# A change to a kernel

A Trainium2 kernel in raw Bass. Each change is traced through the code before it is run; then its result is given, and at the end why.

## The inputs

From the reference program:

~~~python
D_MODEL = 1024
BATCH = 1
SEQ = 1024
DEPTH = 1
DEC_BATCH = 8
DEC_SEQ = 8
PAST_LEN = 2048
PAGE_SIZE = 128
HEAD_DIM = 64
MLA_HEADS = 8
MLA_Q_RANK = 256
MLA_KV_RANK = 128
MLA_NOPE = 64
MLA_ROPE = 32
MLA_V = 64
DIL_HEADS = 8
DIL_PAIRS = ((128, 1), (512, 4), (2048, 16))
MAX_WINDOW = 2048
D_MIX = MLA_HEADS * MLA_V + DIL_HEADS * HEAD_DIM
IN_COLS = MLA_Q_RANK + MLA_KV_RANK + MLA_ROPE + 3 * DIL_HEADS * HEAD_DIM
D_FF = 2816
CONV_W = 3
ROPE_THETA = 10000.0
EPS = 1e-6
Q_BLOCK = 128
NEG = -1e30
MLA_SCALE = (MLA_NOPE + MLA_ROPE) ** -0.5
DIL_SCALE = HEAD_DIM ** -0.5
kernel_name = "hymba_mla_dilated_swa_convffn_step"
_drawn_inputs = setup_inputs
def setup_inputs(seed: int = 0) -> dict:
    key = jax.random.key(seed)
    ks = jax.random.split(key, 32)
    f32 = jnp.float32
    def nrm(k, shape, scale):
        return jax.random.normal(k, shape, f32) * scale
    def gain(k, shape):
        return 1.0 + 0.05 * jax.random.normal(k, shape, f32)
    n_pages = PAST_LEN // PAGE_SIZE
    n_pool = (DEC_BATCH * n_pages * 5) // 4
    w_buf = min(MAX_WINDOW, PAST_LEN)
    page_table = jax.random.permutation(ks[0], n_pool)[:DEC_BATCH * n_pages].reshape(DEC_BATCH, n_pages).astype(jnp.int32)
    return {
        "x_prompt": nrm(ks[1], (BATCH, SEQ, D_MODEL), 1.0),
        "x_sample": nrm(ks[2], (DEC_BATCH, DEC_SEQ, D_MODEL), 1.0),
        "cache_kv_latent": nrm(ks[3], (DEPTH, n_pool, PAGE_SIZE, MLA_KV_RANK), 1.0),
        "cache_k_rope": nrm(ks[4], (DEPTH, n_pool, PAGE_SIZE, MLA_ROPE), 1.0),
        "state_win_k": nrm(ks[5], (DEPTH, DEC_BATCH, w_buf, DIL_HEADS, HEAD_DIM), 1.0),
        "state_win_v": nrm(ks[6], (DEPTH, DEC_BATCH, w_buf, DIL_HEADS, HEAD_DIM), 1.0),
        "state_ffn_conv": nrm(ks[7], (DEPTH, DEC_BATCH, CONV_W - 1, D_FF), 1.0),
        "page_table": page_table,
        "g_attn": gain(ks[8], (DEPTH, D_MODEL)),
        "w_in": nrm(ks[9], (DEPTH, D_MODEL, IN_COLS), D_MODEL ** -0.5),
        "g_q_a": gain(ks[10], (DEPTH, MLA_Q_RANK)),
        "w_q_b": nrm(ks[11], (DEPTH, MLA_Q_RANK, MLA_HEADS * (MLA_NOPE + MLA_ROPE)), MLA_Q_RANK ** -0.5),
        "g_kv_a": gain(ks[12], (DEPTH, MLA_KV_RANK)),
        "w_uk": nrm(ks[13], (DEPTH, MLA_KV_RANK, MLA_HEADS * MLA_NOPE), MLA_KV_RANK ** -0.5),
        "w_uv": nrm(ks[14], (DEPTH, MLA_KV_RANK, MLA_HEADS * MLA_V), MLA_KV_RANK ** -0.5),
        "w_out": nrm(ks[15], (DEPTH, D_MIX, D_MODEL), D_MIX ** -0.5),
        "g_ffn": gain(ks[16], (DEPTH, D_MODEL)),
        "w_gate": nrm(ks[17], (DEPTH, D_MODEL, D_FF), D_MODEL ** -0.5),
        "w_up": nrm(ks[18], (DEPTH, D_MODEL, D_FF), D_MODEL ** -0.5),
        "conv_w": nrm(ks[19], (DEPTH, CONV_W, D_FF), CONV_W ** -0.5),
        "conv_b": nrm(ks[20], (DEPTH, D_FF), 0.01),
        "w_down": nrm(ks[21], (DEPTH, D_FF, D_MODEL), D_FF ** -0.5),
        "g_final": gain(ks[22], (D_MODEL,)),
    }
def setup_inputs(seed=0):
    import zlib
    import numpy as np
    out = dict(_drawn_inputs(seed))
    spreads = {}
    factors = {'cache_k_rope': 3.695, 'g_q_a': 8.0, 'conv_b': 8.0}
    for name, (base, spread) in spreads.items():
        noise = np.random.default_rng([zlib.crc32(name.encode()), seed]).standard_normal(out[name].shape)
        drawn = base * np.exp(spread * noise) if base else spread * noise
        out[name] = __import__('jax').numpy.asarray(drawn.astype(out[name].dtype))
    for name, factor in factors.items():
        out[name] = (out[name] * factor).astype(out[name].dtype)
    return out
~~~

## The kernel

This version passes the check below. Parts that the changes do not touch are left out, as marked.

~~~python
import concourse.bass as bass
from concourse import mybir
from contextlib import ExitStack
import numpy as np
F32 = mybir.dt.float32
F32R = mybir.dt.float32r
I32 = mybir.dt.int32
ALU = mybir.AluOpType
ACT = mybir.ActivationFunctionType
AX = mybir.AxisListType
P = 128
D_MODEL = 1024
SEQ = 1024
DEC_B = 8
DEC_T = 8
# ... lines 16 to 33 left out
PT = SEQ // P
NT = PT + 1
# ... lines 36 to 54 left out
def shape_tables():
# ... lines 56 to 80 left out
    return {
        "rot": rot, "causal": causal, "dilated": dilated, "window": window,
        "fresh": fresh, "own": own, "ident": np.eye(P, dtype=f),
        "fold": np.tile(np.eye(DEC_T, dtype=f), (P // DEC_T, 1)),
# ... lines 85 to 94 left out
    last = False
# ... lines 96 to 107 left out
def staged(eng, prep, main, count=NT, lead=None):
    turns = (count - 2) // 2
    if lead is None:
        prep(Step.of(0))
        prep(Step.of(1))
# ... lines 113 to 115 left out
    with eng.Fori(0, turns) as it:
        for u in range(2):
# ... lines 118 to 120 left out
            prep(ahead)
            main(here)
    for n in range(2 * turns + 1, count):
        here, ahead = Step.of(n), Step.of(n + 1)
        here.last = n == count - 1
        if not here.last:
            ahead.last = n + 1 == count - 1
            prep(ahead)
        main(here)
def project(nc, sem, io):
    ctx = ExitStack()
    with ctx:
# ... lines 133 to 166 left out
        S = {n: sem(n) for n in (
            "p_const wload0 wload1 wload2 wload3 xload0 xload1 rload0 rload1 w_hi w_lo p_half x_ms x_eps x_rs xn_ok xT_ps xT_hi xT_lo "
            "z0_ps z1_ps z2_ps z3_ps c_ms c_eps c_rs cn_ok cT_ps cT_hi cT_lo kr_a kr_ok d_a dq_ok dk_ok dv_ok "
            "q_ps q_nope q_a q_ok kv_ps k_nope k_rope v_ok "
            "o_c o_kr o_dq o_dk o_dv o_q o_k o_v sink").split()}
# ... lines 172 to 195 left out
        def _(sp):
# ... lines 197 to 214 left out
            def store(t, ap, dst, ready, done, count=1):
                sp.wait_ge(S[ready], t.n * count + count)
# ... lines 217 to 258 left out
            for n in "o_dk o_dv".split():
                sp.wait_ge(S[n], 16 * (PT + DEC_B))
            for n in "o_k o_v".split():
                sp.wait_ge(S[n], 16 * PT)
# ... lines 263 to 284 left out
        def _(act):
# ... lines 286 to 296 left out
            def prep(t):
# ... lines 298 to 340 left out
            def lead():
                square(Step.of(0))
                weights(0, 4)
                prep(Step.of(0))
                weights(4, 8)
                square(Step.of(1))
                prep(Step.of(1))
                weights(8, len(loads))
            staged(act, prep, main, lead=lead)
        @block.vector
        def _(dve):
# ... lines 352 to 362 left out
            def prep(t):
# ... lines 364 to 413 left out
            def lead():
                normalize(Step.of(0))
                weights(0, 4)
                prep(Step.of(0))
                weights(4, 8)
                normalize(Step.of(1))
                prep(Step.of(1))
                weights(8, len(loads))
            staged(dve, prep, main, lead=lead)
        @block.tensor
        def _(pe):
            def prep(t):
# ... lines 426 to 476 left out
            staged(pe, prep, main)
class Ring:
    def __init__(self, nc, sem, ps, tag, count):
        self.banks = [ps(f"{tag}_bank{i}", [P, 512]) for i in range(count)]
        self.S = {n: sem(f"{tag}_{n}") for n in ("bank_ps", "bank_hi", "bank_d", "bank_a")}
# ... lines 482 to 497 left out
    def ready(self, eng, e):
        eng.wait_ge(self.S["bank_ps"], self.use[e] + 1)
        return self.bank(e)
# ... lines 501 to 506 left out
class PromptSide:
    def __init__(self, nc, sem, sb, ps, io, kind, ring):
        self.nc, self.io, self.kind, self.ring = nc, io, kind, ring
# ... lines 510 to 514 left out
        self.qn = sb(t("qn"), [P, PT, 2 * self.d])
        self.kn = sb(t("kn"), [P, PT, 2 * self.d])
        self.vn = sb(t("vn"), [P, PT, 2 * HD])
        self.qh, self.kh, self.kl = (sb(t(n), [P, 2, SEQ], F32R) for n in ("qh", "kh", "kl"))
        self.ql = sb(t("ql"), [P, 2, SEQ], F32R) if kind == 0 else None
        self.vh = [sb(t(f"vh{i}"), [P, PT, 2 * HD], F32R) for i in range(2)]
        self.vl = [sb(t(f"vl{i}"), [P, PT, 2 * HD], F32R) for i in range(2)]
        self.ph, self.pl = (sb(t(n), [P, PT, 2, P], F32R) for n in ("ph", "pl"))
# ... lines 523 to 530 left out
        self.S = {n: sem(t(n)) for n in (
            "table q_in0 q_in1 k_in0 k_in1 v_in k_lo k_ok v_hi v_lo neg_go exp recip norm o_ps o_a o_d o_out0 o_out1 sink").split()}
        self.units = [(s + 2) // 2 for s in range(PT)]
        self.STEPS = PAIRS * PT
# ... lines 535 to 539 left out
    def plan(self):
        E = self.events = []
        def prep(n, what, f):
            for h in self.heads():
                E.append((("prep", n, what, h, f), 0.45))
            if self.kind == 1 and what == 1:
                E.append((("swap", n, f), 0))
        def score(k, c, h):
            E.append((("score", k, h, c), (0.18, 0.12)[self.kind] * self.chunks(k % PT)[c][1] / 128))
        E.append((("load_qk", 0), 0))
        E.append((("load_v", 0), 0))
        prep(0, 0, 0)
        prep(0, 1, 0)
        E.append((("split_v", 0), 0))
        for k in range(2):
            for h in range(2):
                score(k, 0, h)
            E.append((("exp", k), 0))
        E.append((("over", 0), 0))
        for k in range(self.STEPS):
            n, s = divmod(k, PT)
            if k:
                E.append((("out", k - 1), 0))
                if s in (0, 4):
                    E.append((("store", (k - 1) // PT, (k - 1) % PT // 4), 0))
            if k + 1 < self.STEPS:
                E.append((("over", k + 1), 0))
            if s == 0:
                if n:
                    pass
                else:
                    prep(0, 0, 1)
                prep(n, 1, 1)
# ... lines 573 to 576 left out
            if s == 5 and more:
                prep(n + 1, 0, 0)
                E.append((("split_v", n + 1), 0))
            if s == 6 and more:
                prep(n + 1, 1, 0)
            todo = []
            if k + 2 < self.STEPS:
                todo = [(c, h) for c in range(len(self.chunks((k + 2) % PT))) for h in range(2)]
            for u in range(self.units[s]):
                E.append((("turn", k, u), 0.11 * 2 * min(2, s + 1 - 2 * u)))
                if u >= 1 and todo and (u >= 3 or todo[0][0] == 0):
                    score(k + 2, *todo.pop(0))
            while todo:
                score(k + 2, *todo.pop(0))
            if k + 2 < self.STEPS:
                E.append((("exp", k + 2), 0))
            if s == 7 and more:
                prep(n + 1, 0, 1)
            E.append((("value", k), 0.36 * (s + 1)))
# ... lines 596 to 598 left out
        for e, _ in E:
            if e[0] == "prep" and e[2] == 1:
# ... lines 601 to 603 left out
    def bank_use(self, e):
        return {"prep": "hd", "score": "d", "turn": "hd"}.get(e[0])
    def sync(self, sp, e):
        S, io, nc = self.S, self.io, self.nc
        what = e[0]
        if what in ("load_qk", "load_v"):
            n = e[1]
            rows = lambda ap: ap.rearrange("(j p) c -> p j c", p=P)
            c = slice(n * 2 * self.d, (n + 1) * 2 * self.d)
            cv = slice(n * 2 * HD, (n + 1) * 2 * HD)
            q, k, v = self.src
            if what == "load_qk":
                if n:
                    self.ring.ready(sp, ("prep", n - 1, 1, self.heads()[-1], 1))
                for f in range(2):
                    j = slice(4 * f, 4 * f + 4)
                    sp.dma_start(self.qn[:, j], rows(q[0:SEQ])[:, j, c]).then_inc(S[f"q_in{f}"], 16)
                    sp.dma_start(self.kn[:, j], rows(k[0:SEQ])[:, j, c]).then_inc(S[f"k_in{f}"], 16)
                    if n == 0 and f == 0:
                        t = io["causal"][:, SEQ - 640:SEQ] if self.kind == 0 else io["dilated"]
                        sp.dma_start(self.table[:], t).then_inc(S["table"], 16)
            else:
                if n:
                    sp.wait_ge(S["v_lo"], n)
                sp.dma_start(self.vn[:], rows(v[0:SEQ])[:, :, cv]).then_inc(S["v_in"], 16)
        elif what == "store":
            n, f = e[1], e[2]
            sp.wait_ge(S["o_a"], n * PT + 4 * f + 4)
            sp.wait_ge(S["o_d"], n * PT + 4 * f + 4)
            sp.dma_start(io["s_o"][self.row0 + n, :, f * 512:(f + 1) * 512], self.ot[:, f * 512:(f + 1) * 512])\
                .then_inc(S[f"o_out{f}"], 16)
    def sync_end(self, sp):
        for f in range(2):
            sp.wait_ge(self.S[f"o_out{f}"], 16 * PAIRS)
    def gpsimd(self, pool, e):
        S, nc = self.S, self.nc
        if e[0] == "over":
            k = e[1]
            s = k % PT
            w = (s + 1) * P
            pool.wait_ge(S["recip"], k + 1)
            for h in range(2):
                p = self.pr[:, k % 2, h, 0:w]
                nc.gpsimd.tensor_scalar(p, p, self.rden[:, k % 2, h:h + 1], 1.0, ALU.mult, ALU.mult)\
                    .then_inc(S["norm"], 1)
        elif e[0] == "split_v":
            n = e[1]
            pool.wait_ge(S["v_in"], 16 * n + 16)
            if n >= 2:
                pool.wait_ge(S["o_ps"], (n - 1) * PT)
            vh, vl = self.vh[n % 2], self.vl[n % 2]
            nc.gpsimd.tensor_scalar(vh[:], self.vn[:], 1.0, 1.0, ALU.mult, ALU.mult).then_inc(S["v_hi"], 1)
            pool.wait_ge(S["v_hi"], n + 1)
            nc.gpsimd.tensor_tensor(vl[:], self.vn[:], vh[:].bitcast(F32), ALU.subtract).then_inc(S["v_lo"], 1)
    def scalar(self, act, e):
        S, R, nc = self.S, self.ring.S, self.nc
        if e[0] == "prep":
            _, n, what, h, f = e
            cols = slice(f * 512, f * 512 + 512)
            hi, bank = (self.qh, self.kh)[what], self.ring.ready(act, e)
            if self.kind == 0:
                nc.scalar.copy(hi[0:QK, h, cols], bank[0:QK]).then_inc(R["bank_hi"], 1)
            else:
                for j in range(2):
                    src = bank[j * HD:(j + 1) * HD]
                    if what == 1:
                        nc.scalar.copy(self.kl[HD:P, j, cols], src).then_inc(S["sink"], 1)
                    nc.scalar.copy(hi[0:HD, j, cols], src).then_inc((S["sink"], R["bank_hi"])[j], 1)
        elif e[0] == "swap":
            _, n, f = e
            cols = slice(f * 512, f * 512 + 512)
            self.ring.done(act, ("prep", n, 1, 0, f))
            nc.scalar.copy(self.kl[0:HD, :, cols], self.kh[HD:P, :, cols]).then_inc(S["k_ok"], 1)
        elif e[0] == "exp":
            k = e[1]
            s = k % PT
            w, last = (s + 1) * P, len(self.chunks(s)) - 1
            for h in range(2):
                self.ring.done(act, ("score", k, h, last))
                p = self.pr[:, k % 2, h, 0:w]
                nc.scalar.activation(p, p, ACT.Exp, bias=self.nm[:, k % 2, last, h:h + 1], scale=-1.0,
                                     accum_out=self.den[:, k % 2, h:h + 1]).then_inc(S["exp"], 1)
        elif e[0] == "turn":
            _, k, u = e
            m = min(2, k % PT + 1 - 2 * u)
            bank = self.ring.ready(act, e)
            if u == 0 and k:
                act.wait_ge(S["o_ps"], k)
            nc.scalar.copy(self.ph[:, 2 * u:2 * u + m], self.turned(bank, m)).then_inc(R["bank_hi"], 1)
        elif e[0] == "out":
            k = e[1]
            n, s = divmod(k, PT)
            act.wait_ge(S["o_ps"], k + 1)
            if s % 4 == 0 and n:
                act.wait_ge(S[f"o_out{s // 4}"], 16 * n)
            nc.scalar.copy(self.ot[0:HD, s * P:(s + 1) * P], self.o_bank[0:HD, 0, :]).then_inc(S["o_a"], 1)
    def vector(self, dve, e):
        S, R, nc = self.S, self.ring.S, self.nc
        if e[0] == "prep":
            _, n, what, h, f = e
            cols = slice(f * 512, f * 512 + 512)
            hi, lo, bank = (self.qh, self.kh)[what], (self.ql, self.kl)[what], self.ring.hi(dve, e)
            if self.kind == 0:
                nc.vector.tensor_tensor(lo[0:QK, h, cols], bank[0:QK], hi[0:QK, h, cols].bitcast(F32),
                                        ALU.subtract).then_inc(R["bank_d"], 1)
                return
            for j in range(2):
                nc.vector.tensor_tensor(hi[HD:P, j, cols], bank[j * HD:(j + 1) * HD],
                                        hi[0:HD, j, cols].bitcast(F32), ALU.subtract)\
                    .then_inc((S["k_lo"], R["bank_d"])[j], 1)
        elif e[0] == "score":
            _, k, h, c = e
            s = k % PT
            c0, w = self.chunks(s)[c]
            bank = self.ring.ready(dve, e)
            if k < 2:
                dve.wait_ge(S["table"], 16)
            else:
                b = k - 2
                u = min((c0 + w + 2 * P - 1) // (2 * P), self.units[b % PT])
                self.ring.ready(dve, ("turn", b, u - 1))
# ... lines 725 to 729 left out
            if c:
                self.ring.done(dve, ("score", k, h, 0))
# ... lines 732 to 736 left out
        elif e[0] == "over":
            k = e[1]
            dve.wait_ge(S["exp"], 2 * k + 2)
            nc.vector.reciprocal(self.rden[:, k % 2, :], self.den[:, k % 2, :]).then_inc(S["recip"], 1)
        elif e[0] == "turn":
            _, k, u = e
            m = min(2, k % PT + 1 - 2 * u)
            nc.vector.tensor_tensor(self.pl[:, 2 * u:2 * u + m], self.turned(self.ring.hi(dve, e), m),
                                    self.ph[:, 2 * u:2 * u + m].bitcast(F32), ALU.subtract).then_inc(R["bank_d"], 1)
        elif e[0] == "out":
            k = e[1]
            n, s = divmod(k, PT)
# ... lines 749 to 752 left out
    def tensor(self, pe, e):
        S, R, nc = self.S, self.ring.S, self.nc
        if e[0] == "prep":
            _, n, what, h, f = e
            pe.wait_ge(S[("q_in0", "q_in1", "k_in0", "k_in1")[2 * what + f]], 16 * n + 16)
            src, bank = (self.qn, self.kn)[what], self.ring.take(pe, e)
# ... lines 759 to 765 left out
        elif e[0] == "score":
            _, k, h, c = e
            n, s = divmod(k, PT)
# ... lines 769 to 772 left out
            if s % 4 == 0 and h == 0 and c == 0:
                for what in range(2):
                    self.ring.done(pe, ("prep", n, what, self.heads()[-1], s // 4))
                if self.kind == 1:
                    pe.wait_ge(S["k_ok"], self.k_units["prep", n, 1, 0, s // 4])
# ... lines 778 to 784 left out
        elif e[0] == "turn":
# ... lines 786 to 789 left out
            for i in range(min(2, k % PT + 1 - 2 * u)):
# ... lines 791 to 794 left out
        elif e[0] == "value":
            k = e[1]
            n, s = divmod(k, PT)
# ... lines 798 to 803 left out
            for u in range(self.units[s]):
                self.ring.done(pe, ("turn", k, u))
# ... lines 806 to 810 left out
class LatentSide:
    def __init__(self, nc, sem, sb, ps, io, prompt):
        self.nc, self.io = nc, io
        self.ring, self.ident, self.zero, self.zero_in = prompt.ring, prompt.ident, prompt.table, prompt.S["table"]
# ... lines 815 to 831 left out
        self.fold = sb("m_fold", [P, NS])
# ... lines 833 to 844 left out
        self.S = {n: sem("m_" + n) for n in (
            "pages const q_in w_in new_in c_new0 c_new1 c_new2 qn_ok q3_h q3_l w_h w_l rw3_h rw3_l pre_h "
            "r3_h r3_l c_hi cs neg_go turn_go exp recip stored").split()}
# ... lines 848 to 854 left out
    def plan(self):
        B = DEC_B
        E = self.events = []
        early = self.early = [("setup",), ("load", 0, 0), ("load", 0, 1), ("load", 0, 2), ("load", 0, 3), ("pre_uk",), ("pre_qn",), ("pre_qr",), ("pre_new",),
                              ("pre_lat", 0), ("pre_lat", 1), ("rows", 0)]
        early += [("load", 1, i) for i in range(4)]
        for g in range(4 * B + 6):
# ... lines 862 to 866 left out
            if b < B:
                E.append((("cT", g), 0.45))
            if 1 <= g <= 4 * B:
                E.append((("s", g - 1), 0.95))
            if h == 0 and 1 <= b <= B:
                E.append((("exp", b - 1), 0))
# ... lines 873 to 878 left out
            if h == 0 and b < B:
                E.append((("s_new", b), 0.4))
            if h == 1 and 2 <= b <= B + 1:
                E.append((("fold", b - 2), 0.9))
# ... lines 883 to 888 left out
        E.append((("final",), 2.0))
    def bank_use(self, e):
        if e[0] in ("pre_qr", "rT", "o", "final"):
            return "a"
        if e[0] in ("s", "s_new"):
            return "d"
        if e[0] in ("pre_uk", "pre_qn", "pre_new", "pre_lat", "cT", "fold", "p", "p_new"):
# ... lines 896 to 898 left out
    def sync(self, sp, e):
        S, io = self.S, self.io
        if e[0] == "setup":
# ... lines 902 to 907 left out
            for i in range(2):
                sp.dma_start(self.fresh[i * NS:(i + 1) * NS, :], io["fresh"]).then_inc(S["const"], 16)
                sp.dma_start(self.fold[i * NS:(i + 1) * NS, :], io["ident"][0:NS, 0:NS]).then_inc(S["const"], 16)
            sp.wait_ge(S["pages"], 16)
        elif e[0] == "load":
# ... lines 913 to 915 left out
            if b == 2 and h == 0:
# ... lines 917 to 919 left out
                self.ring.ready(sp, ("pre_uk",))
            if b >= 3:
                self.ring.ready(sp, ("cT", 4 * (b - 3) + 3))
# ... lines 923 to 933 left out
        elif e[0] == "final":
# ... lines 935 to 938 left out
    def gpsimd(self, pool, e):
        S, nc = self.S, self.nc
        if e[0] == "rows":
            g = e[1]
            b, h = divmod(g, 4)
            r3, r = self.r3[g % 2], self.r[b % 2][:, 4 * h:4 * h + 4, :]
            pool.wait_ge(S[f"r_in{b % 2}{h}"], 64 * (b // 2) + 64)
            if g >= 2:
                self.ring.ready(pool, ("rT", g - 2))
            nc.gpsimd.tensor_scalar(r3[:, :, 0:ROPE], r, 1.0, 1.0, ALU.mult, ALU.mult).then_inc(S["r3_h"], 1)
            nc.gpsimd.tensor_scalar(r3[:, :, 2 * ROPE:], r, 1.0, 1.0, ALU.mult, ALU.mult).then_inc(S["r3_h"], 1)
            pool.wait_ge(S["r3_h"], 2 * g + 2)
            nc.gpsimd.tensor_tensor(r3[:, :, ROPE:2 * ROPE], r, r3[:, :, 0:ROPE].bitcast(F32), ALU.subtract)\
                .then_inc(S["r3_l"], 1)
        elif e[0] == "c_split":
            _, b, i = e
            if i == 0:
                if b:
                    self.ring.ready(pool, ("o", b - 1))
                else:
                    self.ring.ready(pool, ("pre_lat", 1))
            for h in ((0, 1), (1, 2), (3,))[i]:
                pool.wait_ge(S[f"c_in{b % 3}{h}"], 64 * (b // 3) + 64)
            if i == 2:
                pool.wait_ge(S[f"c_new{b % 3}"], 16 * (b // 3) + 16)
            parts = ([(P, 0, 6)], [(P, 6, 12)], [(P, 12, 16), (DEC_T, 16, 17)])[i]
            for n, j0, j1 in parts:
                c, hl = self.c[b % 3][0:n, j0:j1, :], self.c_hl[0:n, j0:j1, :]
                nc.gpsimd.tensor_scalar(hl[:, :, 0:P], c, 1.0, 1.0, ALU.mult, ALU.mult).then_inc(S["c_hi"], 1)
            pool.wait_ge(S["c_hi"], 4 * b + (1, 2, 4)[i])
            for n, j0, j1 in parts:
                c, hl = self.c[b % 3][0:n, j0:j1, :], self.c_hl[0:n, j0:j1, :]
                last = nc.gpsimd.tensor_tensor(hl[:, :, P:], c, hl[:, :, 0:P].bitcast(F32), ALU.subtract)
                if j1 != PAGES:
                    last.then_inc(S["cs"], 1)
    def scalar(self, act, e):
        S, R, nc = self.S, self.ring.S, self.nc
        k = e[0]
        bank = self.ring.ready(act, e) if self.bank_use(e) in ("a", "hd") else None
        if k == "setup":
            act.wait_ge(S["q_in"], 32)
            nc.scalar.copy(self.qn.rearrange("p (h c) -> p h c", h=HEADS), self.q[:, :, 0:NOPE]).then_inc(S["qn_ok"], 1)
            nc.scalar.copy(self.q3[:, :, 0:ROPE], self.q[:, :, NOPE:]).then_inc(S["q3_h"], 1)
            nc.scalar.copy(self.q3[:, :, ROPE:2 * ROPE], self.q[:, :, NOPE:]).then_inc(S["q3_h"], 1)
            act.wait_ge(S["new_in"], 32)
            nc.scalar.copy(self.rw3[:, 0:ROPE], self.rw[:]).then_inc(S["rw3_h"], 1)
            nc.scalar.copy(self.rw3[:, 2 * ROPE:], self.rw[:]).then_inc(S["rw3_h"], 1)
            act.wait_ge(S["w_in"], 16)
            nc.scalar.copy(self.wuv_h[:], self.wuv).then_inc(S["w_h"], 1)
        elif k == "pre_uk":
            nc.scalar.copy(self.ukT_h, bank[:].rearrange("p (i n) -> p i n", i=PAIRS)).then_inc(R["bank_hi"], 1)
        elif k == "pre_qn":
            nc.scalar.copy(self.qnT_h, bank[:, 0:PAIRS * NS].rearrange("p (i n) -> p i n", i=PAIRS)).then_inc(R["bank_hi"], 1)
        elif k == "pre_qr":
            nc.scalar.copy(self.q_r[:].rearrange("p b (h t) -> p b h t", h=HEADS),
                           bank[0:3 * ROPE].rearrange("p (h b t) -> p b h t", h=HEADS, b=DEC_B)).then_inc(R["bank_a"], 1)
        elif k == "pre_new":
            nc.scalar.copy(self.rwT[:], bank[0:3 * ROPE, P:P + NS]).then_inc(S["pre_h"], 1)
            nc.scalar.copy(self.cwT_h[:], bank[:, 0:NS]).then_inc(R["bank_hi"], 1)
        elif k == "pre_lat":
            i = e[1]
            nc.scalar.copy(self.mine(self.q_h, i), self.latent(bank)).then_inc(R["bank_hi"], 1)
        elif k == "cT":
            g = e[1]
            nc.scalar.copy(self.cT_h[g % 2][:], bank[:]).then_inc(R["bank_hi"], 1)
        elif k == "rT":
            g = e[1]
            nc.scalar.copy(self.rT[g % 2][:], bank[0:3 * ROPE]).then_inc(R["bank_a"], 1)
        elif k == "exp":
            b = e[1]
            self.ring.done(act, ("s", 4 * b + 3))
            p = self.pr[self.half(b), :]
            nc.scalar.activation(p, p, ACT.Exp, bias=self.st[self.half(b), 4:5], scale=-1.0,
                                 accum_out=self.st[self.half(b), 6:7]).then_inc(S["exp"], 1)
        elif k == "p":
            _, b, i = e
            if b:
                self.ring.ready(act, ("o", b - 1))
            nc.scalar.copy(self.pT[:, 8 * i:8 * i + 8, 0:NS], bank[:].rearrange("p (j n) -> p j n", j=8))\
                .then_inc(R["bank_hi"], 1)
        elif k == "p_new":
            nc.scalar.copy(self.pT[0:DEC_T, PAGES, 0:NS], bank[0:DEC_T, 0:NS]).then_inc(R["bank_hi"], 1)
        elif k == "o":
            b = e[1]
            act.wait_ge(S["recip"], 2 * b + 2)
            if b:
                self.ring.ready(act, ("fold", b - 1))
            nc.scalar.activation(self.oe[:], bank[:, 0:2 * P], ACT.Copy, scale=self.st[:, 7:8]).then_inc(R["bank_a"], 1)
        elif k == "fold":
            b = e[1]
            nc.scalar.copy(self.ol_h[:, :, b * DEC_T:(b + 1) * DEC_T],
                           bank[:, 0:NS].rearrange("p (h t) -> p h t", h=HEADS)).then_inc(R["bank_hi"], 1)
        elif k == "final":
            o = bank[:].rearrange("p (i e n) -> p i e n", i=PAIRS, e=2)
            nc.scalar.copy(self.oT[0:HD], o[0:HD, :, 0]).then_inc(S["pre_h"], 1)
            nc.scalar.copy(self.oT[HD:P], o[HD:P, :, 1]).then_inc(R["bank_a"], 1)
    def mine(self, t, i):
        return t[:].rearrange("p b (i e t) -> p e b i t", i=PAIRS, e=2)[:, i]
    def latent(self, bank):
        return bank[:, 0:PAIRS * NS].rearrange("p (i b t) -> p b i t", i=PAIRS, b=DEC_B)
    def vector(self, dve, e):
        S, R, nc = self.S, self.ring.S, self.nc
        sub = lambda out, a, b: nc.vector.tensor_tensor(out, a, b.bitcast(F32), ALU.subtract)
        k = e[0]
        if k == "setup":
            dve.wait_ge(S["q3_h"], 2)
            sub(self.q3[:, :, 2 * ROPE:], self.q[:, :, NOPE:], self.q3[:, :, 0:ROPE]).then_inc(S["q3_l"], 1)
            dve.wait_ge(S["rw3_h"], 2)
            sub(self.rw3[:, ROPE:2 * ROPE], self.rw[:], self.rw3[:, 0:ROPE]).then_inc(S["rw3_l"], 1)
            dve.wait_ge(S["w_h"], 1)
            sub(self.wuv_l[:], self.wuv, self.wuv_h[:]).then_inc(S["w_l"], 1)
        elif k == "pre_uk":
            bank = self.ring.hi(dve, e)
            sub(self.ukT_l, bank[:].rearrange("p (i n) -> p i n", i=PAIRS), self.ukT_h).then_inc(R["bank_d"], 1)
        elif k == "pre_qn":
            bank = self.ring.hi(dve, e)
            sub(self.qnT_l, bank[:, 0:PAIRS * NS].rearrange("p (i n) -> p i n", i=PAIRS), self.qnT_h).then_inc(R["bank_d"], 1)
        elif k == "pre_new":
            bank = self.ring.hi(dve, e)
            sub(self.cwT_l[:], bank[:, 0:NS], self.cwT_h[:]).then_inc(R["bank_d"], 1)
        elif k == "pre_lat":
            i = e[1]
            bank = self.ring.hi(dve, e)
            sub(self.mine(self.q_l, i), self.latent(bank), self.mine(self.q_h, i)).then_inc(R["bank_d"], 1)
        elif k == "cT":
            g = e[1]
            bank = self.ring.hi(dve, e)
            sub(self.cT_l[g % 2][:], bank[:], self.cT_h[g % 2][:]).then_inc(R["bank_d"], 1)
        elif k in ("s", "s_new"):
            b, h = divmod(e[1], 4) if k == "s" else (e[1], 4)
            rows = self.half(b)
            bank = self.ring.ready(dve, e)
# ... lines 1071 to 1074 left out
            if e == ("s_new", 0):
                dve.wait_ge(S["const"], 64)
                dve.wait_ge(self.zero_in, 16)
            if b >= 2:
                self.ring.ready(dve, ("p_new", b - 2))
                self.ring.ready(dve, ("p", b - 2, 1))
            low, at = HUGE, 0
            if k == "s":
                self.ring.done(dve, ("s", e[1] - 1) if h else ("s_new", b))
# ... lines 1084 to 1087 left out
        elif k == "p":
            _, b, i = e
            if i == 0:
                dve.wait_ge(S["exp"], b + 1)
# ... lines 1092 to 1101 left out
        elif k == "fold":
# ... lines 1103 to 1107 left out
    def tensor(self, pe, e):
        S, R, nc = self.S, self.ring.S, self.nc
# ... lines 1110 to 1115 left out
        if k == "pre_uk":
# ... lines 1117 to 1126 left out
        elif k == "pre_qr":
# ... lines 1128 to 1138 left out
        elif k == "pre_lat":
            j = e[1]
            self.ring.done(pe, ("pre_uk",))
# ... lines 1142 to 1148 left out
        elif k == "cT":
# ... lines 1150 to 1162 left out
        elif k in ("s", "s_new"):
# ... lines 1164 to 1167 left out
            if k == "s":
                i = e[1] % 2
                self.ring.done(pe, ("cT", e[1]))
# ... lines 1171 to 1173 left out
            else:
                if b == 0:
                    self.ring.done(pe, ("pre_new",))
                    self.ring.done(pe, ("pre_qr",))
                    self.ring.done(pe, ("pre_lat", 1))
                    self.ring.done(pe, ("pre_lat", 0))
                t = slice(b * DEC_T, (b + 1) * DEC_T)
                x, xl, y, out = self.cwT_h[:, t], self.cwT_l[:, t], self.rwT[:, t], bank[:, 0:DEC_T]
                product(out, ((qh, x), (qh, xl), (ql, x), (qr, y))).then_inc(R["bank_ps"], 1)
        elif k in ("p", "p_new"):
            b = e[1]
            rows = self.half(b)
            one = self.ident[rows, rows]
            pe.wait_ge(S["exp"], b + 1)
            pe.sem_inc(S["turn_go"])
            if k == "p":
                for j in range(8):
                    at = (8 * e[2] + j) * P
                    last = nc.tensor.transpose(bank[:, j * NS:(j + 1) * NS], self.pr[rows, at:at + P], one)
                last.then_inc(R["bank_ps"], 1)
            else:
                nc.tensor.transpose(bank[0:DEC_T, 0:NS], self.pr[rows, PAST:PAST + DEC_T], one).then_inc(R["bank_ps"], 1)
        elif k == "o":
            b = e[1]
            pe.wait_ge(S["cs"], 3 * b + 3)
            self.ring.done(pe, ("p", b, 1))
            self.ring.done(pe, ("p_new", b))
            terms = [(self.pT[:, j, :], self.c_hl[:, j, :]) for j in range(PAGES)]
            terms += [(self.pT[0:DEC_T, PAGES, :], self.c_hl[0:DEC_T, PAGES, :])]
            product(bank[:, 0:2 * P], terms).then_inc(R["bank_ps"], 1)
        elif k == "fold":
            b = e[1]
            self.ring.done(pe, ("o", b))
            if b == 0:
                pe.wait_ge(S["const"], 64)
            product(bank[:, 0:NS], [(self.oe[:, i * P:(i + 1) * P], self.fold[:]) for i in range(2)])\
                .then_inc(R["bank_ps"], 1)
        elif k == "final":
            self.ring.done(pe, ("fold", DEC_B - 1))
            pe.wait_ge(S["w_l"], 1)
            for h in range(HEADS):
                cols = slice(h // 2 * P, h // 2 * P + P)
                last = product(bank[:, h * NS:(h + 1) * NS], ((self.wuv_h[:, cols], self.ol_h[:, h]),
                                                                (self.wuv_h[:, cols], self.ol_l[:, h]),
                                                                (self.wuv_l[:, cols], self.ol_h[:, h])))
            last.then_inc(R["bank_ps"], 1)
def weave(sides, spans):
    timed = []
    for i, (side, (a, b)) in enumerate(zip(sides, spans)):
        for n, e in enumerate(side.early if i else ()):
            timed.append((0.005 + 0.002 * n, i, e))
        total, t = sum(w for _, w in side.events), 0
        for e, w in side.events:
            timed.append((a + (b - a) * t / total, i, e))
            t += w
    return [(i, e) for _, i, e in sorted(timed, key=lambda x: x[0])]
def turns_of(order, later):
# ... lines 1231 to 1238 stand in the diff
        ps = lambda n, s: ctx.enter_context(nc.psum_tensor(n, s, F32))
        ring = Ring(nc, sem, ps, "a", 7)
        prompt = PromptSide(nc, sem, sb, ps, io, 0, ring)
        sample = LatentSide(nc, sem, sb, ps, io, prompt)
        sides = (prompt, sample)
        turns = turns_of(weave(sides, ((0, 1), (0.09, 0.97))), LATENT_LATER)
        ring.plan(turns, sides)
        block = ctx.enter_context(nc.Block())
        @block.sync
        def _(sp):
            for i, e in turns["sync"]:
                sides[i].sync(sp, e)
            for side in sides:
                side.sync_end(sp)
        @block.gpsimd
        def _(pool):
            for i, e in turns["gpsimd"]:
                sides[i].gpsimd(pool, e)
        @block.scalar
        def _(act):
            for i, e in turns["scalar"]:
                sides[i].scalar(act, e)
        @block.vector
        def _(dve):
            for i, e in turns["vector"]:
                sides[i].vector(dve, e)
        @block.tensor
        def _(pe):
            for i, e in turns["tensor"]:
                sides[i].tensor(pe, e)
class WindowSide:
    def __init__(self, nc, sem, sb, ps, io, prompt):
        self.nc, self.io = nc, io
        self.ring, self.ident = prompt.ring, prompt.ident
        self.window = sb("w_window", [P, WIN_KEYS])
        self.own = sb("w_own", [P, HW])
        self.fold = sb("w_fold", [P, DEC_T])
        self.qT_h, self.qT_l = sb("w_qth", [P, PAIRS, NS], F32R), sb("w_qtl", [P, PAIRS, NS], F32R)
        self.qb_h, self.qb_l = ([sb(f"w_qb{n}{i}", [P, i * NS + PAIRS * STEP], F32R) for i in range(2)] for n in "hl")
        self.k = [sb(f"w_k{i}", [P, 4, HW]) for i in range(3)]
        self.v = [sb(f"w_v{i}", [P, 4, HW]) for i in range(2)]
        self.v_h = [sb(f"w_vh{i}", [P, 4, HW], F32R) for i in range(2)]
        self.v_l = [sb(f"w_vl{i}", [P, 4, HW], F32R) for i in range(2)]
        self.kT_h = [sb(f"w_kth{i}", [P, 512], F32R) for i in range(2)]
        self.kT_l = [sb(f"w_ktl{i}", [P, 512], F32R) for i in range(2)]
        self.pr = sb("w_p", [P, WIN_KEYS])
        self.pT = sb("w_pt", [P, 12, 2 * NS], F32R)
        self.o = sb("w_o", [P, HW])
        self.q = self.o[0:NS, :]
        self.oT = sb("w_ot", [P, PAIRS, NS])
        self.st = sb("w_st", [P, 6])
        self.SC, self.O = (ps(f"w_{n}_ps", [P, 512]) for n in "so")
        self.S = {n: sem("w_" + n) for n in (
            "const q_in k_in0 k_in1 k_in2 k_new0 k_new1 k_new2 v_in0 v_in1 v_new0 v_new1 pads neg_go turn_go "
            "qb s_ps s_free exp recip v_hi v_ok o_ps o_ok stored").split()}
        self.plan()
    KEYS = ((96, 96, 96, 96), (96 + DEC_T, 96, 96, 96), (P, P, P, P))
    AT = (0, 384, 776)
    def plan(self):
        B = DEC_B
        E = self.events = []
        self.early = [("setup",)] + [("load_k", m) for m in range(3)] + [("pre",), ("load_v", 0), ("load_v", 1), ("q_block", 0), ("q_block", 1)]
        for g in range(12 * B + 14):
            b, j = divmod(g, 12)
            if b < B:
                E.append((("k_turn", g), 0.5))
            if 1 <= g <= 12 * B:
                E.append((("score", g - 1), 0.56))
                if j % 4 == 0:
# ... lines 1308 to 1310 left out
                    if j == 0:
                        E.append((("exp", b - 1), 0))
                        if b + 1 < B:
                            E.append((("q_block", b + 1), 0))
# ... lines 1315 to 1317 left out
            if j % 4 == 1 and 0 <= m < 3 * B:
                E.append((("v_split", m), 0))
                if m + 2 < 3 * B:
                    E.append((("load_v", m + 2), 0))
            if j % 4 == 0 and 1 <= m <= 3 * B:
                E.append((("value", (m - 1) // 3, (m - 1) % 3), 2.0))
            if j == 1 and 2 <= b:
                E.append((("fold", b - 2), 0.9))
        E.append((("final",), 0))
    def bank_use(self, e):
        return {"pre": "hd", "k_turn": "hd", "p_turn": "hd", "fold": "a"}.get(e[0])
# ... lines 1329 to 1340 left out
    def sync(self, sp, e):
        S, io = self.S, self.io
        if e[0] == "setup":
            sp.dma_start(self.q[:], io["s_dq"][SEQ:TOK, :]).then_inc(S["q_in"], 16)
        elif e[0] == "pre":
            for i in range(2):
                sp.dma_start(self.window[i * NS:(i + 1) * NS, :], io["window"]).then_inc(S["const"], 16)
                sp.dma_start(self.own[i * NS:(i + 1) * NS, :], io["own"]).then_inc(S["const"], 16)
            sp.dma_start(self.fold[:], io["fold"]).then_inc(S["const"], 16)
        elif e[0] == "load_k":
            m = e[1]
            if m >= 3:
                self.ring.ready(sp, ("k_turn", 4 * (m - 3) + 3))
            self.rows(sp, self.k[m % 3], "state_win_k", "s_win_k", m, f"k_in{m % 3}", f"k_new{m % 3}")
        elif e[0] == "load_v":
            m = e[1]
            if m >= 2:
                sp.wait_ge(S["v_ok"], m - 1)
            self.rows(sp, self.v[m % 2], "state_win_v", "s_win_v", m, f"v_in{m % 2}", f"v_new{m % 2}")
        elif e[0] == "final":
            self.ring.done(sp, ("fold", DEC_B - 1))
            sp.dma_start(io["s_o"].rearrange("k p t -> p k t")[:, PAIRS:, SEQ:TOK], self.oT[:]).then_inc(S["stored"], 16)
    def sync_end(self, sp):
        sp.wait_ge(self.S["stored"], 16)
    def gpsimd(self, pool, e):
        S, nc = self.S, self.nc
        if e[0] == "setup":
            for a in (*self.qb_h, *self.qb_l):
                nc.gpsimd.memset(a[:].bitcast(F32), 0.0).then_inc(S["pads"], 1)
        elif e[0] == "v_split":
            m = e[1]
            b, u = divmod(m, 3)
            pool.wait_ge(S[f"v_in{m % 2}"], 16 * (m // 2) + 16)
            if u == 1:
                pool.wait_ge(S[f"v_new{m % 2}"], 16 * len([x for x in range(m + 1) if x % 3 == 1 and x % 2 == m % 2]))
            if m >= 2:
                pool.wait_ge(S["o_ps"], m - 1)
            v, hi, lo = self.v[m % 2], self.v_h[m % 2], self.v_l[m % 2]
            parts = ([(FAR_ROWS, 0, 4)], [(FAR_ROWS + DEC_T, 0, 1), (FAR_ROWS, 1, 4)], [(P, 0, 4)])[u]
            for n, t0, t1 in parts:
                nc.gpsimd.tensor_scalar(hi[0:n, t0:t1], v[0:n, t0:t1], 1.0, 1.0, ALU.mult, ALU.mult).then_inc(S["v_hi"], 1)
            pool.wait_ge(S["v_hi"], m + 1 + (m + 2) // 3)
            for n, t0, t1 in parts:
                last = nc.gpsimd.tensor_tensor(lo[0:n, t0:t1], v[0:n, t0:t1], hi[0:n, t0:t1].bitcast(F32), ALU.subtract)
            last.then_inc(S["v_ok"], 1)
    def scalar(self, act, e):
        S, R, nc = self.S, self.ring.S, self.nc
        bank = self.ring.ready(act, e) if self.bank_use(e) else None
        if e[0] == "pre":
            nc.scalar.copy(self.qT_h[:], bank[:, 0:PAIRS * NS].rearrange("p (i n) -> p i n", i=PAIRS)).then_inc(R["bank_hi"], 1)
        elif e[0] == "q_block":
            b = e[1]
            if b == 0:
                act.wait_ge(S["pads"], 4)
                self.ring.done(act, ("pre",))
            if b >= 2:
                act.wait_ge(S["s_ps"], 12 * (b - 1))
            for qb, qT in ((self.qb_h[b % 2], self.qT_h), (self.qb_l[b % 2], self.qT_l)):
                block = qb[:, b % 2 * NS:].rearrange("p (i n) -> p i n", i=PAIRS)
                for i in range(2):
                    r = slice(i * HD, (i + 1) * HD)
                    nc.scalar.copy(block[r, :, i * DEC_T:(i + 1) * DEC_T],
                                   qT[r, :, b * DEC_T:(b + 1) * DEC_T].bitcast(F32)).then_inc(S["qb"], 1)
        elif e[0] == "k_turn":
            g = e[1]
            w = sum(self.KEYS[g % 12 // 4])
            nc.scalar.copy(self.kT_h[g % 2][:, 0:w], bank[:, 0:w]).then_inc(R["bank_hi"], 1)
        elif e[0] == "exp":
            b = e[1]
            rows = self.half(b)
            act.wait_ge(S["s_free"], 3 * b + 3)
            nc.scalar.activation(self.pr[rows, :], self.pr[rows, :], ACT.Exp, bias=self.st[rows, 2:3], scale=-1.0,
                                 accum_out=self.st[rows, 4:5]).then_inc(S["exp"], 1)
        elif e[0] == "p_turn":
            _, b, i = e
            if b:
                act.wait_ge(S["o_ps"], 3 * b)
            t, n, r = ((slice(0, 8), 8, FAR_ROWS + DEC_T), (slice(8, 12), 4, P))[i]
            nc.scalar.copy(self.pT[0:r, t, 0:NS], bank[0:r, 0:n * NS].rearrange("p (j n) -> p j n", j=n))\
                .then_inc(R["bank_hi"], 1)
        elif e[0] == "fold":
            b = e[1]
            nc.scalar.copy(self.oT[:, :, b * DEC_T:(b + 1) * DEC_T],
                           bank[:, 0:PAIRS * DEC_T].rearrange("p (i t) -> p i t", i=PAIRS)).then_inc(R["bank_a"], 1)
    def vector(self, dve, e):
        S, R, nc = self.S, self.ring.S, self.nc
        sub = lambda out, a, b: nc.vector.tensor_tensor(out, a, b.bitcast(F32), ALU.subtract)
        if e[0] == "pre":
            bank = self.ring.hi(dve, e)
            sub(self.qT_l[:], bank[:, 0:PAIRS * NS].rearrange("p (i n) -> p i n", i=PAIRS), self.qT_h[:])\
                .then_inc(R["bank_d"], 1)
        elif e[0] == "k_turn":
            g = e[1]
            w = sum(self.KEYS[g % 12 // 4])
            bank = self.ring.hi(dve, e)
            sub(self.kT_l[g % 2][:, 0:w], bank[:, 0:w], self.kT_h[g % 2][:, 0:w]).then_inc(R["bank_d"], 1)
        elif e[0] == "score":
            g = e[1]
            b, j = divmod(g, 12)
            if j % 4 != 3:
                return
            u, rows = j // 4, self.half(b)
            w = sum(self.KEYS[u])
            cols = slice(self.AT[u], self.AT[u] + w)
            dve.wait_ge(S["s_ps"], g + 1)
            if g == 3:
                dve.wait_ge(S["const"], 80)
            if b >= 2:
                self.ring.ready(dve, ("p_turn", b - 2, 1))
            low = HUGE
            if u:
                dve.wait_ge(S["s_free"], 3 * b + u)
                low = self.st[rows, u - 1:u]
            dve.sem_inc(S["neg_go"])
            nc.vector.tensor_tensor_reduce(
                out=self.pr[rows, cols], in0=self.SC[rows, 0:w], in1=self.window[rows, cols], scale=-DIL_SCALE,
                scalar=low, op0=ALU.add, op1=ALU.min, accum_out=self.st[rows, u:u + 1]).then_inc(S["s_free"], 1)
        elif e[0] == "p_turn":
            _, b, i = e
            if i == 0:
                dve.wait_ge(S["exp"], b + 1)
                if b:
                    dve.wait_ge(S["o_ok"], b)
                for h in range(2):
                    nc.vector.reciprocal(self.st[h * NS:(h + 1) * NS, 5:6], self.st[self.half(b), 4:5]).then_inc(S["recip"], 1)
# ... lines 1466 to 1469 left out
        elif e[0] == "value":
# ... lines 1471 to 1475 left out
            self.ring.ready(dve, ("fold", b - 1) if b else ("pre",))
            nc.vector.scalar_tensor_tensor(self.o[:], self.O[:], self.st[:, 5:6], self.own[:], ALU.mult, ALU.mult)\
                .then_inc(S["o_ok"], 1)
    def tensor(self, pe, e):
        S, R, nc = self.S, self.ring.S, self.nc
        bank = self.ring.take(pe, e) if self.bank_use(e) else None
        if e[0] == "pre":
# ... lines 1483 to 1487 left out
        elif e[0] == "k_turn":
# ... lines 1489 to 1500 left out
        elif e[0] == "score":
# ... lines 1502 to 1509 left out
            self.ring.done(pe, ("k_turn", g))
# ... lines 1511 to 1515 left out
            last.then_inc(S["s_ps"], 1)
        elif e[0] == "p_turn":
            _, b, i = e
            rows = self.half(b)
            pe.wait_ge(S["exp"], b + 1)
# ... lines 1521 to 1527 left out
        elif e[0] == "value":
# ... lines 1529 to 1540 left out
        elif e[0] == "fold":
            b = e[1]
            pe.wait_ge(S["o_ok"], b + 1)
            for i in range(PAIRS):
                last = nc.tensor.matmul(bank[:, i * DEC_T:(i + 1) * DEC_T], self.o[:, i * P:(i + 1) * P], self.fold[:],
                                        start=True, stop=True)
            last.then_inc(R["bank_ps"], 1)
def dilated_attention(nc, sem, io):
    with ExitStack() as ctx:
        sb = lambda n, s, d=F32: ctx.enter_context(nc.sbuf_tensor(n, s, d))
        ps = lambda n, s: ctx.enter_context(nc.psum_tensor(n, s, F32))
        ring = Ring(nc, sem, ps, "l", 5)
# ... lines 1553 to 1555 left out
        turns = turns_of(weave(sides, ((0, 1), (0.04, 0.97))), DILATED_LATER)
# ... lines 1557 to 1580 left out
def output_projection(nc, sem, io):
    acc, hT_h, hT_l = io["acc"], io["hT_h"], io["hT_l"]
    ctx = ExitStack()
    with ctx:
# ... lines 1585 to 1599 left out
        S = {n: sem("o_" + n) for n in (
            "const x_in w_in0 w_in1 w_in2 w_in3 w_in4 w_in5 w_in6 w_in7 t_in w_hi w_lo t_hi t_lo m_ps h_ok ms eps rs hn_ok x_ps x_hi x_lo c_half pad").split()}
# ... lines 1602 to 1604 left out
        def _(sp):
# ... lines 1606 to 1614 left out
            sp.dma_start(acc[0:NS, PT, :], io["x_sample"]).then_inc(S["x_in"], 16)
            load(Step.of(1), slice(P, 2 * P), P)
            sp.wait_ge(S["w_lo"], KC)
            sp.dma_start(acc[:, 0:PT, :], io["x_prompt"].rearrange("(t p) d -> p t d", p=P)).then_inc(S["x_in"], 16)
            with sp.Fori(2, PT) as n:
                load(Step(n, None, None), bass.ds(n * P, P), P)
            load(Step.of(PT), slice(SEQ, TOK), NS)
# ... lines 1622 to 1662 left out
        def _(dve):
            nc.vector.memset(acc[NS:P, PT, :], 0.0).then_inc(S["pad"], 1)
# ... lines 1665 to 1697 left out
        def _(pe):
            def prep(t):
# ... lines 1700 to 1719 left out
            staged(pe, prep, main)
def gated_mlp(nc, sem, io):
# ... lines 1722 to 1729 left out
    with ctx:
# ... lines 1731 to 1754 left out
        S = {n: sem("f_" + n) for n in (
            "const rows g_in u_in d_in g_hi u_hi d_hi g_lo u_lo d_lo g_ps u_ps d_ps coef_ps coef copied gx_ok tap1 conv "
            "conv_s1 conv_s silu mul_s mul a_hi a_lo d_add pad c_half ms eps rs y_ok out out0 out1 last_ps last_ev sink").split()}
# ... lines 1758 to 1767 left out
        def _(sp):
# ... lines 1769 to 1794 left out
            def tail(i):
                for t in range(NT):
                    sp.wait_ge(S["y_ok"], t + 1)
                    dst, n = (io["y_prompt"][t * P:(t + 1) * P, :], P) if t < PT else (io["y_sample"], NS)
# ... lines 1799 to 2105 left out
~~~

## The check

Each version is built for the chip and then run in the instruction-level simulator with its race detector on. The run must end, and the outputs must be finite and agree with the reference within bounds. A version can fail by a data race, a semaphore race, a deadlock, NaN or inf, wrong values, a read of memory that it has not written, or a refusal by the build. The simulator fills memory that was never written with NaN and refuses most reads of bytes that still belong to an earlier tile. The race detector takes semaphore waits and drains, with what follows from them, as order. Queue order serves between TensorE's matmuls and transposes, except in the row-tile case below; on another engine it does not order a compute instruction's write after an earlier compute instruction's read, whatever the distance. It also counts as data races, when nothing orders them, two engines on one PSUM bank and 32-partition quadrant, reads included; two matmuls from different row tiles of one tiling mode into one bank and quadrant; and two Pool instructions in which different Q7 cores both read or both write the same 16 partitions, the cores being counted from each operand's start partition. A wait on an engine's compute instruction covers its earlier compute instructions. Most reads of SBUF or PSUM bytes last written under another tensor's name are refused, padding included.

## Change 1, to the kernel above

~~~diff
--- before.py
+++ after.py
@@ -1231,8 +1231,22 @@
     return {eng: [x for _, x in sorted(((n + later.get(eng, {}).get((x[0], x[1][0]), 0), x) for n, x in enumerate(order)),
                                        key=lambda at: at[0])]
             for eng in ("sync", "gpsimd", "scalar", "vector", "tensor")}
-LATENT_LATER = {}
-DILATED_LATER = {}
+LATENT_LATER = {
+    "gpsimd": {(0, "over"): 8, (0, "split_v"): 11},
+    "scalar": {(0, "exp"): 1, (0, "out"): 4, (0, "prep"): -1, (0, "turn"): -2, (1, "cT"): 2, (1, "exp"): 5,
+        (1, "final"): 8, (1, "p"): -1, (1, "pre_qr"): 8, (1, "pre_uk"): -3, (1, "setup"): 5},
+    "vector": {(0, "out"): -1, (0, "prep"): 1, (0, "score"): -1, (1, "cT"): 4, (1, "fold"): 3, (1, "p"): 1,
+        (1, "s"): 2, (1, "s_new"): 1, (1, "setup"): 9},
+    "tensor": {(0, "prep"): -1, (0, "turn"): -2, (1, "cT"): 2, (1, "final"): 5, (1, "fold"): 1, (1, "o"): -1,
+        (1, "p"): 3},
+}
+DILATED_LATER = {
+    "gpsimd": {(1, "v_split"): -15},
+    "scalar": {(0, "exp"): 3, (0, "out"): 4, (0, "prep"): -3, (0, "swap"): 5, (1, "exp"): 3, (1, "fold"): 2,
+        (1, "k_turn"): -1, (1, "q_block"): -4},
+    "vector": {(0, "over"): -3, (0, "score"): -1, (1, "pre"): 3, (1, "score"): 1, (1, "value"): 2},
+    "tensor": {(0, "prep"): -5, (0, "turn"): -2, (0, "value"): 2, (1, "k_turn"): -1, (1, "score"): 1},
+}
 def latent_attention(nc, sem, io):
     with ExitStack() as ctx:
         sb = lambda n, s, d=F32: ctx.enter_context(nc.sbuf_tensor(n, s, d))
~~~

### Trace

1. The diff, by hunk. One hunk only. `LATENT_LATER` goes from empty to offsets for gpsimd, scalar, vector and tensor. `DILATED_LATER` does the same with other numbers. Each offset is added to an event's position in the woven order, per engine, side and kind. No buffer, bank count, semaphore name or shape changes. What moves is the order of existing events on each queue; `ring.plan(turns, sides)` now receives unequal orders.

2. What the sort guarantees. The key is `n + later...get((x[0], x[1][0]), 0)`, and Python's sort is stable. All events of one side and kind get one offset, so they keep their mutual order. Semaphores that count one kind (`exp`, `norm`, `recip`, `o_ps`, `v_ok`, `s_ps`) keep their counts. Sync has no entry and is unchanged.

3. Do counters shared between kinds break? `bank_ps` is raised on PE, `bank_hi` and `bank_a` on Scalar, `bank_d` on Vector, each from one engine. Their thresholds come from `ring.plan`, which is given the per-engine orders; its body is among the lines left out. `pre_h` is raised by `pre_new` and `final`, both Scalar, and offset +8 on `final` leaves it last. `neg_go` and `turn_go` are only raised in the printed lines.

4. Latent start: does Vector's late `setup` (+9) fall behind something that needs it? PE's `pre_new` plausibly needs `rw3_l`, which Vector raises in `setup`. The prompt weight is roughly 150, so 0.005 corresponds to about 0.75. Taking setup as position 0, the weave is about: prep 1, load 2, prep and load 3-4, load 5, split_v 6, score 7, load 8, score 9, exp 10, score 11, pre_uk 12, score 13, pre_qn 14, pre_qr 15, exp, over, over, prep, pre_new 20. Vector's setup lands at 9 and `pre_new` stays at 20, so setup still leads. Vector's setup waits on Scalar's setup, at 5.

5. Scalar at the same start: `pre_uk` moves to 9, still behind setup at 5, and `pre_qn` at 14 follows setup, which raises `qn_ok`. `pre_qr` moves to 23, after `pre_new` at 20. Its bank is held longer; the ring has 7 banks, and the next PE takes after 15 are prep, pre_new, prep, pre_lat 0, pre_lat 1 and so on, so the seventh lies beyond 23. No circle appears.

6. Latent pool: `over` +8 can fall behind `c_split`, which waits on `("o", b - 1)`. Could PE need that `over` before reaching `o`? `over` k+1 stands a step ahead of turn k+1. The shortest step puts turn, two scores, exp, value, out and over between them, with latent events woven in, about 11 or more positions where `c_split` events stand. An `over` pushed past `c_split` stood at most 8 before it, so its turn, even at -2, comes after `c_split`'s place and after `o`. `split_v` at +11 is issued at s == 5 for the next pair, whose first value is several steps away.

7. Dilated: PE `prep` at -5. Does it pass a score that still reads the old K? `prep(n + 1, 1, 0)` at s == 6 lets Scalar overwrite `kh` columns 0:512. Counting back from its position r: over r-1, out r-2, value r-3, exp r-4, last score of the old pair r-5 at latest (nearer lines 573 to 576 can only push it further back). The key r-5 ties, and the stable sort leaves the score first. PE's queue serves between TensorE instructions, and Scalar's write waits on that prep's `bank_ps`. It closes, exactly. The Q half at s == 5 overwrites columns read by rows 0 to 3, scored long before.

8. Dilated: `swap` at +5 reads `kh[HD:P]`. The next Vector write there is `prep(n + 1, 1, f)`, which waits on Scalar's `bank_hi` of that prep. Scalar issues it at least six steps later for f = 0, so the swap is earlier on Scalar, and a wait on an engine covers its earlier instructions. PE scores wait on `k_ok`.

9. Dilated: Vector `over` at -3 against Scalar `exp` at +3. Let the last score of k+2 be at q: exp q+1, value q+2, out q+3, over q+4. Vector has score at q-1 and over at q+1, so the producer leads. Scalar has exp at q+4 and turn(k+1, 0) at about q+5. That turn waits `o_ps` for value(k), on PE at q+4, behind PE's turn at q+3. Value(k) waits Vector's turns of step k, all of them before `over` on Vector. No circle: Scalar's turn stands behind exp, and PE's value leads to Vector turns already issued.

10. Does `out` at +4 trap the next value? Taking out(k) at x, the shortest following step puts out(k+1) at x+7 and turn(k+2, 0) at x+9, moved to x+7 in the latent order. Out(k) is at x+4, so Scalar frees the accumulator before a turn that waits for value(k+1).

11. Are the double buffers still protected? `pr`, written by score k, still waits turn(k-2) on PE, which follows the pool's normalisation and the exp; `den` and `rden` inherit that. `ph` waits `o_ps`. These waits are in the events and moved with them.

12. Dilated: `v_split` at -15. It waits `v_in`, `v_new` and `o_ps` at m-1, so the overwrite of `v_h` stays ordered wherever it is issued. As a hang: value(m-2) stands five groups before v_split(m), usually over 20 positions. In the tail groups are sparse; values of weight 2.0 leave perhaps 7 positions, so v_split(23) may precede value(21) by about 8. An `over` trapped there serves a turn a whole step later, which PE reaches after value(21). `load_v` m+2 still follows `v_ok`.

13. Window `q_block` at -4: with k_turn g at position p, q_block lands about p or later, and k_turn(g) at p-1, k_turn(g-1) earlier. Its `s_ps` wait needs score(g-1), which needs k_turn(g-1), already issued on Scalar. Latent `p` at -1 against exp at +5: the placing of `p` is among lines 883 to 888, left out; no printed line shows `p` overtaking exp.

14. Weighing. Waits travel with events, order inside a kind is kept, and no circle was found. The riskiest new access is Scalar's overwrite of `kh` behind PE prep at -5, closed by the stable tie at r-5 and the `bank_ps` wait. The residual risk is a circle in unseen placements or ring arithmetic. The forecast is a pass.

Verdict before the run: it passes the check (chance of passing: 78 in 100).

### Result

The version failed with a data race.

~~~text
RaceCondition: Single-core race (core 0)
WRITE(w_kth0) without proper synchronization with prior op READ(w_kth0) which is PE instruction #3204, but this WRITE is only synchronized with PE instructions through #3201.
Prior Instruction I-12006 :  PE Matmult out=[dt.float32@w_s_ps_set:[[512, 128], [1, 512]]] in=[dt.float32r@w_kth0_set:[[512, 128], [1, 512]], dt.float32r@w_qbl0_set:[[576, 128], [1, 128]]] start_tensor_calc=False stop_tensor_calc=False tile_size=(128, 128) tile_position=(0, 0)  update:S[w_s_ps]++1
Current Instruction I-9905 : ACT TensorCopy wait:S[l_bank_ps]>=38 out=[dt.float32r@w_kth0_set:[[512, 128], [1, 512]]] in=[dt.float32@l_bank2_set:[[512, 128], [1, 512]]]  update:S[l_bank_hi]++1
~~~

## Trying a fix

The WRITE is Scalar's `k_turn` copy into `w_kth0`, waiting only for `l_bank_ps` 38; that covers PE through #3201. The READ is PE #3204, the score matmul that raises `w_s_ps`. `kT_h[g % 2]` has two buffers and Scalar has no wait on scores, so k_turn(g) on PE must follow score(g-2). In the weave it does, at p against p-1 when adjacent. `(1, "k_turn"): -1` gives p-1 and `(1, "score"): 1` gives p, so they swap and `bank_ps` no longer covers the read. Vector's `kT_l` write, behind that same copy, is exposed too. The repair must put score(g-2) first again. Dropping the score offset makes a tie at p-1, which the stable sort settles for the score; a Scalar wait on `s_ps` would serve, but adds a circle risk. Latent `cT` moves later (+2) while `s` stays, so it lacks this slip.

~~~diff
--- before.py
+++ after.py
@@ -1246,5 +1246,5 @@
         (1, "k_turn"): -1, (1, "q_block"): -4},
     "vector": {(0, "over"): -3, (0, "score"): -1, (1, "pre"): 3, (1, "score"): 1, (1, "value"): 2},
-    "tensor": {(0, "prep"): -5, (0, "turn"): -2, (0, "value"): 2, (1, "k_turn"): -1, (1, "score"): 1},
+    "tensor": {(0, "prep"): -5, (0, "turn"): -2, (0, "value"): 2, (1, "k_turn"): -1},
 }
 def latent_attention(nc, sem, io):
~~~

PE issues score(g-2) before k_turn(g) even when they are adjacent, so the `bank_ps` wait covers the readers of both `kT_h` and `kT_l`. No wait or count is added. The score keeps its woven place, still behind k_turn(g-1) and behind a prompt value delayed by 2 whenever Vector needs that value first, so no circle appears. What remains is a second fault in unseen placements, such as `p_turn`, or in the tail that the first race hid. Chance of passing: 83 in 100.

The patched version passed the check.

The run confirms that restoring score g-2 ahead of `k_turn` g on PE cures the race and brings no deadlock; the patched version was not run on a chip. It gives up one offset, PE's delay of the window score, and adds no wait. The protection still rests on queue order, so later offsets can break it. "Scalar has no wait on scores" is true of `k_turn`, but not of Scalar as a whole: `q_block` has `act.wait_ge(S["s_ps"], 12 * (b - 1))`. The argument that no circle appears rests partly on left-out lines, among them those of PE's window score and of the ring's bank waits; for these the run is the evidence.

## Why change 1 failed

A wait on an engine's compute instruction covers its earlier compute instructions, as the check states, and nothing later. Before the change the plan's order of `k_turn` g-1, score g-2, `k_turn` g on PE, together with Scalar's `bank_ps` wait, protected both halves of the `kT` buffers.

A chip could give wrong results too: the Trainium skill's overview calls unsynced concurrent access to the same memory a real hazard, and Scalar could overwrite an operand not yet read.

The trace in hindsight. Step 13 met the place and missed it. It placed `k_turn` on Scalar only ("k_turn(g) at p-1") to look for a deadlock, and did not set PE's `k_turn` -1 against PE's score +1. Step 11 asked whether double buffers are protected and listed `pr`, `den`, `rden` and `ph`, leaving out `kT_h`. Step 14's "Waits travel with events" does not cover this pair, whose protection sat in PE order between two kinds. Step 14 also misplaced the risk: the `kh` overwrite that it called the riskiest access holds, and the fault was not the circle that it named as the residual risk.

The tie arithmetic that step 7 applied to `prep` would have shown it. `E.append((("k_turn", g), 0.5))` is followed directly by `E.append((("score", g - 1), 0.56))`, and in iterations where `j % 4` is 2 or 3 the printed lines add no window event after it. Where neither a prompt event nor a `p_turn` falls between, score g-2 stands directly before `k_turn` g. Step 2's claim about order inside a kind is true, but does not reach this pair of kinds.

To carry over. When a change shifts event kinds by different offsets on one queue, take each reused buffer whose rewrite waits only for the instruction that produces its new data, and check from the sort keys that the old reader still precedes that producer on its engine.
